# A change to a kernel

A Trainium2 kernel in raw Bass. Each change is traced through the code before it is run; then its result is given, and at the end why.

## The inputs

From the reference program:

~~~python
D_MODEL = 1024
BATCH = 1
SEQ = 1024
DEPTH = 1
DEC_BATCH = 8
DEC_SEQ = 4
PAST_LEN = 2048
PAGE_SIZE = 128
HEAD_DIM = 64
A_HEADS = 8
A_WIDTH = A_HEADS * HEAD_DIM
B_HEADS = 8
B_KV_HEADS = 2
B_GROUP = B_HEADS // B_KV_HEADS
B_WIDTH = B_HEADS * HEAD_DIM
B_KV_WIDTH = B_KV_HEADS * HEAD_DIM
MIX_WIDTH = A_WIDTH + B_WIDTH
DECAY_LORA = 64
ICLR_LORA = 64
GATE_LORA = 128
SHIFT_W = 3 * A_WIDTH + DECAY_LORA + ICLR_LORA + GATE_LORA
IN_W = SHIFT_W + B_WIDTH + 2 * B_KV_WIDTH
WINDOW = 128
ATTN_BLOCK = 128
N_GROUPS = 4
EXPERTS_PER_GROUP = 4
N_EXPERTS = N_GROUPS * EXPERTS_PER_GROUP
TOP_K_INNER = 2
EXPERT_FF = 512
MOE_BLOCK = 128
RMS_EPS = 1e-6
LNX_EPS = 64e-5
DECAY_OFFSET = 0.5
kernel_name = "hymba_rwkv7_swa_sink_hiermoe_step"
~~~

The reference program's inputs, by name, type and shape:

~~~text
x_prompt: float32 [1, 1024, 1024]
x_sample: float32 [8, 4, 1024]
state_rwkv: float32 [1, 8, 8, 64, 64]
state_shift: float32 [1, 8, 1792]
cache_win_k: float32 [1, 8, 128, 2, 64]
cache_win_v: float32 [1, 8, 128, 2, 64]
norm_mix_g: float32 [1, 1024]
w_in: float32 [1, 1024, 2560]
mu_shift: float32 [1, 1792]
w_decay0: float32 [1, 512]
w_decay_up: float32 [1, 64, 512]
w_iclr0: float32 [1, 512]
w_iclr_up: float32 [1, 64, 512]
w_gate_up: float32 [1, 128, 512]
k_k: float32 [1, 512]
k_a: float32 [1, 512]
r_k: float32 [1, 8, 64]
lnx_g: float32 [1, 512]
lnx_b: float32 [1, 512]
attn_sink: float32 [1, 8]
attn_norm_g: float32 [1, 512]
w_out: float32 [1, 1024, 1024]
norm_ffn_g: float32 [1, 1024]
w_route_group: float32 [1, 1024, 4]
b_route_group: float32 [1, 4]
w_route_expert: float32 [1, 1024, 16]
b_route_expert: float32 [1, 16]
w_exp_gate: float32 [1, 16, 1024, 512]
w_exp_up: float32 [1, 16, 1024, 512]
w_exp_down: float32 [1, 16, 512, 1024]
norm_final_g: float32 [1024]
~~~

## The kernel

This version passes the check below. Parts that the changes do not touch are left out, as marked.

~~~python
import numpy as np
import concourse.bass as bass
from concourse import mybir
from contextlib import ExitStack
F32 = mybir.dt.float32
I32 = mybir.dt.int32
U8 = mybir.dt.uint8
ALU = mybir.AluOpType
ACT = mybir.ActivationFunctionType
AX = mybir.AxisListType
P = 128
D = 1024
KB = D // P
SEQ = 1024
# ... lines 15 to 29 left out
HP = AH // 2
# ... lines 31 to 47 left out
LV = 6
CH = 64
NC = SEQ // CH
NB_ = 2
JB = NT // NB_
DECAY = float(np.exp(-0.5))
RMS_EPS, LNX_EPS = 1e-6, 64e-5
LOG_EXP = "natural_log_exp_and_others"
SRC_BLOCK = [14, 15, 16, 17, 4, 5, 6, 7, 0, 1, 2, 3, 8, 9, 10, 11, 18, 19, 12, 13]
Q_, KK_, VV_, LORA, GD = 0, 16, 17, 18, 19
K_, R_, V_ = (lambda hp: 4 + hp), (lambda hp: 8 + hp), (lambda hp: 12 + hp)
ORDER = [KK_, VV_, 0, 1, 2, 3, LORA] + [f(hp) for hp in range(HP) for f in (K_, V_, R_)] + [GD]
THIRDS = [(0, 0), (1, 0), (0, 1), (1, 1), (0, 2), (1, 2)] + [(n, g) for n in range(2, 20) for g in range(3)]
ARENA = 20 * W + KB * W + HP * W1 + 15504
SEMS = """vecs_in shift_in x0 x1 x2 x3 sumsq ms_ok std_ok h_ok hT_ps hT_ok vec_ps vec_ok w0 w1 w2 p_ps p_ok
# ... lines 63 to 69 stand in the diff
ln_ok fs_pe fs_dve fs_act f_mean f_yc f_sq f_var f_std f_gate f_sc f_mx wo_in x2_in g_in g_ps g_x2 g_lt g_lt_ok g_lg
h2o0 h2o1 hot hot_ps i_ok n_rounds
t1_ok smp4_ok lg_ok
xa_ps xa_ok xb_ps xb_ok gu_ps sl_ok ac_ok ya_ps yo_act yo_dve yst0 yst1 wd0 wd1 passed s_ok dve_r xg0 xg1 xq0 xq1
fin xs_in fo_out fn_act fn_dve """
SORT_W = 4 * NE + 2 * NE + 1
def constants():
    i = np.arange(P)
    ident = np.eye(P)
    head_ones = (i[:, None] // HD == i[None, :] // HD) * 1.0
    strict = (i[:, None] < i[None, :]) * 1.0
    r, k = i % CH, np.arange(CH)
    m64 = np.concatenate([r[:, None] < k[None, :], r[:, None] <= k[None, :]], axis=1) * 1.0
    eye64 = np.tile(np.eye(HD), (2, 1))
# ... lines 84 to 87 left out
    table = np.concatenate([ident, head_ones, head_ones / HD, strict, m64, eye64, ones, iota, tokid, tokid <= TOK, TOK + i[:, None] + 1, 4 * (TOK + P + i[:, None] % 32 + 1), i[:, None] // 32 - 4, i[:, None] % 32 == np.arange(32)[None, :]], axis=1)
    levels = []
    for lv in range(LV):
        m = 1 << lv
        low = (k[:, None] // (2 * m) == k[None, :] // (2 * m)) & (k[:, None] % (2 * m) >= m) & (k[None, :] % (2 * m) < m)
        levels += [np.tile(low, (2, 1)), np.tile(low.T, (2, 1))]
# ... lines 94 to 117 left out
TABLE = ["ident", "head_ones", "head_mean", "strict", "m64", "eye64", "ones", "iota", "tokid", "valid", "spareA", "spareB", "quarter", "stack"]
TABLE_W = dict(ident=P, head_ones=P, head_mean=P, strict=P, m64=P, eye64=HD, ones=P, iota=CAP, tokid=NT + 1, valid=NT + 1, spareA=1, spareB=1, quarter=1, stack=32)
VECS = ["norm_mix_g", "mu_shift", "w_decay0", "w_iclr0", "k_k", "k_a", "r_k", "lnx_g", "lnx_b", "attn_norm_g", "norm_ffn_g"]
VEC_ROWS = [8, 14, 4, 4, 4, 4, 4, 4, 4, 4, 8]
def program(nc, i, o):
    ctx = ExitStack()
    with ctx:
# ... lines 125 to 129 left out
        at, T = 0, {}
        for n in TABLE:
            T[n] = table[:, at:at + TABLE_W[n]]
            at += TABLE_W[n]
        ident = T["ident"]
        level = sb("level", [P, 2 * LV * CH], U8)
# ... lines 136 to 166 left out
        levelf = part(KN0 + P, 2 * LV * CH)
# ... lines 168 to 175 left out
        NBT = [part(a + W1, SEQ) for a in kn]
# ... lines 177 to 203 left out
        D_ = {}
        for n, a in (("Vt", C0), ("Bt", C0 + 1024), ("ZG", C0 + 2048), ("TT", C0 + 4096), ("LB", WR0), ("LK", WR0 + 2048), ("M", WR0 + 4096)):
            D_[n] = part(a, 2048 if n in ("ZG", "LB", "LK", "M") else 1024)
        assert C0 + 5120 <= WR0
        Kt = pT[:, LORA, 0:1024].rearrange("p (b j c) -> p b j c", b=NB_, j=JB)
        Vt, Bt = (D_[n].rearrange("p (b j c) -> p b j c", b=NB_, j=JB) for n in ("Vt", "Bt"))
        ZG, M, LB, LK = (D_[n].rearrange("p (b u j c) -> p b u j c", b=NB_, u=2, j=JB) for n in ("ZG", "M", "LB", "LK"))
        TT = D_["TT"].rearrange("p (b h t) -> p b h t", b=NB_, h=2 * JB)
        TLU = D_["M"].rearrange("p (b a h t) -> p b a h t", b=NB_, a=2, h=2 * JB)
        TL, U = TLU[:, :, 0], TLU[:, :, 1]
        so1 = sb("so1", [HD, P])
        Sout = [part(C0 + 5120, P)[0:HD], so1[:, :], D_["TT"][0:HD, 0:P], D_["TT"][0:HD, P:2 * P]]
# ... lines 216 to 314 left out
        for n, k in (("stackP", 32), ("key", 16), ("above", 16), ("t32", 32), ("cp", 16), ("capE", 16), ("ct", 18),
# ... lines 316 to 340 left out
        ps = ctx.enter_context(nc.psum_tensor("ps", [P, 8, 512], F32))
# ... lines 342 to 359 left out
        def row(h):
            return slice(h % 2 * HD, (h % 2 + 1) * HD)
        def chunk(c):
            return slice(c * CH, (c + 1) * CH)
        def nth(hp, b, lv, levels):
            return NB_ * levels * hp + NB_ * (lv - 1) + b + 1
        def z_of(hp):
            return pT[:, K_(hp), 1:1 + SEQ]
# ... lines 368 to 380 left out
        def _(sp):
# ... lines 382 to 432 left out
            for gp in range(GRP // 2):
                sp.dma_start(sinkb[:, 4 * gp:4 * gp + 4].rearrange("p (v n) -> p v n", v=BKV), i["attn_sink"].rearrange("o (v g n) -> o g v n", v=BKV, n=2)[:, gp].to_broadcast([P, BKV, 2])).then_inc(s["bias_in"], 16)
            for kv in range(BKV):
                sp.dma_start(sinks[:, kv:kv + 1], sink[kv * GRP:(kv + 1) * GRP][:, None, None].to_broadcast([GRP, NS, 1])).then_inc(s["bias_in"], 16)
# ... lines 437 to 441 left out
            for n, (dst, src) in enumerate((("cache_win_k_sample", "cache_win_k"), ("cache_win_v_sample", "cache_win_v"))):
                flat = lambda ap: ap[0].rearrange("b t v d -> b t (v d)")
                sp.dma_start(flat(o[dst])[:, 0:WIN - DT, :], flat(i[src])[:, DT:, :]).then_inc(s["win_out"], 16)
                sp.dma_start(flat(o[dst])[:, WIN - DT:, :], kvnew[:, n * P:(n + 1) * P]).then_inc(s["win_out"], 16)
# ... lines 446 to 463 left out
            sp.wait_ge(s["scaled"], 2 * HP)
# ... lines 465 to 490 left out
            sp.wait_ge(s["ryl_ok"], NB_ * HP)
# ... lines 492 to 502 left out
            sp.dma_start(gffn, i["norm_ffn_g"].to_broadcast([P, D])).then_inc(s["g_in"], 16)
# ... lines 504 to 506 left out
            sp.dma_start(rbias[:, 0:NG], i["b_route_group"].to_broadcast([P, NG])).then_inc(s["g_in"], 16)
            sp.dma_start(rbias[:, NG:NG + NE], i["b_route_expert"].to_broadcast([P, NE])).then_inc(s["g_in"], 16)
# ... lines 509 to 519 left out
            sp.dma_start(gfin, i["norm_final_g"][None, :].to_broadcast([P, D])).then_inc(s["shift_in"], 16)
# ... lines 521 to 598 left out
        def piece(p):
            return slice(p * 512, (p + 1) * 512)
# ... lines 601 to 606 left out
        def _(pe):
# ... lines 608 to 642 left out
            def lora(hp):
                c = slice(hp * P, (hp + 1) * P)
# ... lines 645 to 659 left out
            def kk_norm(hp):
                pe.wait_ge(s["kk_sq"], hp + 1)
                pe.wait_ge(s["gates_ok"], 2 * hp + 2)
                for g, (a, m) in enumerate(G3B):
                    last = pe.matmul(ps[:, 2 + g, 0:m], T["head_ones"], tD[:, a:a + m], start=True, stop=True)
                last.then_inc(s["kk_ps"], 1)
            def bonus(hp):
                pe.wait_ge(s["bonus_in"], hp + 1)
                for g, (a, m) in enumerate(G3B):
                    last = pe.matmul(ps[:, 5 + g, 0:m], T["head_ones"], tB[:, a:a + m], start=True, stop=True)
# ... lines 670 to 735 left out
            def s_scores(kv):
                r = slice(kv * HD, (kv + 1) * HD)
# ... lines 738 to 755 left out
            def s_out():
                pe.wait_ge(s["sa_act"], 7)
                for kv in range(BKV):
                    r = slice(kv * HD, (kv + 1) * HD)
# ... lines 760 to 802 left out
            QUAD = ((0, 0), (1, 1), (0, 1), (1, 0))
            SQUARE = ((0, 0), (1, 0), (0, 1), (1, 1))
            SWAP = ((0, 0), (0, 1), (1, 1), (1, 0))
            def r_turn(hp, b):
                m = 2 * hp + b
                if m == 0:
                    pe.wait_ge(s["scaled"], 2)
# ... lines 810 to 814 left out
                for n, src in enumerate((v_of(hp), z_of(hp), KBT[hp], NBT[hp])):
                    for j in range(JB):
                        last = pe.transpose(ps[:, 4 * b + n, j * P:(j + 1) * P], src[:, (JB * b + j) * P:(JB * b + j + 1) * P], ident)
                    last.then_inc(s["rt_ps"], 1)
            def r_left(hp, b):
                m = 2 * hp + b
                for n, L in enumerate((NBT, KBT)):
                    pe.wait_ge(s["rt_act"], 3 * m + 2 * n + 1)
                    pe.wait_ge(s["rt_dve"], m + 1)
                    for j in range(JB):
                        for e, u in QUAD:
                            ct = chunk(2 * (JB * b + j) + e)
# ... lines 827 to 843 stand in the diff
                                         start=True, stop=True)
                last.then_inc(s["rg_ps"], 1)
# ... lines 846 to 852 stand in the diff
                    for e, u in SQUARE:
                        last = pe.matmul(ps[row(e ^ u), 4 * b + u, j * CH:(j + 1) * CH], LB[row(e), b, u, j, 0:CH], TL[row(e), b, JB * u + j, :],
                                         start=True, stop=True)
                last.then_inc(s["ru_ps"], 1)
            def r_x(hp, b, lv):
                pe.wait_ge(s["ru_ok"], nth(hp, b, lv, LV - 1))
                pe.wait_ge(s["tr_own"], nth(hp, b, lv, LV - 1))
                pe.wait_ge(s["tr_ok"], nth(hp, b, lv, LV - 1))
                for j in range(JB):
                    for e, u in SWAP:
                        r, h = row(e ^ u), JB * u + j
                        last = pe.matmul(ps[row(e), 4 * b + u, (JB + j) * CH:(JB + j + 1) * CH], TT[r, b, h, :], U[r, b, h, :], start=True, stop=True)
                last.then_inc(s["rx_ps"], 1)
            def r_xt(hp, b):
                pe.wait_ge(s["ru_ok"], nth(hp, b, LV - 1, LV - 1))
                pe.wait_ge(s["tr_own"], nth(hp, b, LV - 1, LV - 1))
                pe.wait_ge(s["tr_ok"], nth(hp, b, LV - 1, LV - 1))
                for h in range(2 * JB):
                    for e in range(2):
                        last = pe.matmul(ps[row(e), 4 * b + 2, h * CH:(h + 1) * CH], U[row(e), b, h, :], TT[row(e), b, h, :], start=True, stop=True)
                last.then_inc(s["rxt_ps"], 1)
            def r_m(hp, b):
                m = 2 * hp + b
                pe.wait_ge(s["rg_ok"], m + 1)
                pe.wait_ge(s["rxt_ok"], m + 1)
                for j in range(JB):
                    for e, u in SWAP:
                        r = row(e ^ u)
                        last = pe.matmul(ps[row(e), 4 * b + u, j * P:(j + 1) * P], TT[r, b, JB * u + j, :], ZG[r, b, u, j, :], start=True, stop=True)
                last.then_inc(s["rm_ps"], 1)
            def both(b, u, j):
                first = C0 + 1024 + (b * JB + j) * P + u * HD
                second = WR0 + ((b * 2 + u) * JB + j) * P + CH
                return part(first, 2 * (second - first)).rearrange("p (a c) -> p a c", a=2)[:, :, 0:CH]
# ... lines 887 to 892 stand in the diff
                    pe.wait_ge(s["f_mx"], 1)
                for j in range(JB):
                    for e, u in QUAD:
                        out = ps[row(u), 4 * b + 2 + e, :].rearrange("p (a j t) -> p a j t", a=2, j=JB)[:, :, j]
                        last = pe.matmul(out, M[row(e), b, u, j, 0:HD], both(b, u, j)[row(e)], start=True, stop=True)
                last.then_inc(s["rra_ps"], 1)
            def r_s(hp, b):
                pe.wait_ge(s["rm_ok"], 4 * hp + 2 * b + 2)
                for j in range(JB):
                    for e, u in QUAD:
                        pe.matmul(ps[row(u), 4 * b + e, j * CH:(j + 1) * CH], Kt[row(e), b, j, row(u)], Vt[row(e), b, j, row(u)],
                                  start=True, stop=False, skip_group_check=True)
                    for e, u in QUAD:
                        last = pe.matmul(ps[row(u), 4 * b + e, j * CH:(j + 1) * CH], Bt[row(e), b, j, row(u)], M[row(e), b, u, j, HD:],
                                         start=False, stop=True, skip_group_check=True)
                last.then_inc(s["rs_ps"], 1)
            def r_local(hp, b):
                m = 2 * hp + b
                pe.wait_ge(s["re_ok"], 2 * m + 2)
                for j in range(JB):
                    for e, u in QUAD:
                        pe.matmul(ps[row(u), 4 * b + 2 + e, j * CH:(j + 1) * CH], Vt[row(e), b, j, row(u)], LK[row(e), b, u, j, CH:],
                                  start=True, stop=False, skip_group_check=True)
                    for e, u in QUAD:
                        last = pe.matmul(ps[row(u), 4 * b + 2 + e, j * CH:(j + 1) * CH], M[row(e), b, u, j, HD:], LB[row(e), b, u, j, CH:],
                                         start=False, stop=True, skip_group_check=True)
                last.then_inc(s["ryl_ps"], 1)
            def r_step(hp, c):
                if c == 1:
                    pe.wait_ge(s["rs_ok"], 2 * hp + 2)
                    pe.wait_ge(s["re_ok"], 4 * hp + 4)
                    if hp + 1 < HP:
                        pe.wait_ge(s["rg_ok"], 2 * hp + 4)
# ... lines 926 to 929 left out
                for u in range(2):
                    last = pe.matmul(ps[row(u), 7, 0:HD], z_of(hp)[row(u), chunk(c)], NBT[hp][row(u), chunk(c - 1)], start=True, stop=True)
                last.then_inc(s["rsc_ps"], 1)
            def r_read(hp):
# ... lines 934 to 938 left out
                for c in range(1, NC):
                    for u in range(2):
                        last = pe.matmul(ps[row(u), 3 + c % 2 * 4, c // 2 * CH:(c // 2 + 1) * CH], NBT[hp][row(u), chunk(c - 1)], r_of(hp)[row(u), chunk(c)],
                                         start=True, stop=True)
                last.then_inc(s["ryy_ps"], 1)
            def b_sums(n, g):
                if g == 0:
                    pe.wait_ge(s["f_sq"], n + 1)
                    if n == 0:
                        pe.wait_ge(s["rg_ok"], 1)
                    elif n == 2:
                        pe.wait_ge(s["f_mx"], 1)
                        pe.wait_ge(s["rg_ok"], 3)
                last = pe.matmul(ps[:, 3, :], T["ones"], osq[:, g, :], start=(n % 2 == 0 and g == 0), stop=(n % 2 == 1 and g == 1))
# ... lines 953 to 960 left out
            def sf_turn(h, bank):
                pe.wait_ge(s["rsb_ok"], (NC - 1) * (h + 1))
                if h < HP - 2:
                    pe.wait_ge(s["rg_ok"], 2 * (h + 2) + 1)
                pe.transpose(ps[0:HD, bank, 0:P], NBT[h][:, chunk(NC - 1)], ident).then_inc(s["sf_ps"], 1)
            def g_mean(h, p, bank):
# ... lines 967 to 971 left out
                pe.matmul(ps[:, bank, :], T["head_mean"], YT[h][:, piece(p)], start=True, stop=True).then_inc(s["f_mean"], 1)
            def g_var(h, p, bank):
# ... lines 974 to 976 left out
                pe.matmul(ps[:, bank, :], T["head_mean"], gsq[:, piece(p)], start=True, stop=True).then_inc(s["f_var"], 1)
# ... lines 978 to 989 left out
            def y_mean():
                pe.wait_ge(s["fs_act"], 1)
                pe.matmul(ps[:, 6, 0:P], T["head_mean"], yS.rearrange("p h t -> p (h t)"), start=True, stop=True).then_inc(s["fs_pe"], 1)
            def y_var():
                pe.wait_ge(s["fs_act"], 2)
                pe.matmul(ps[:, 6, 0:P], T["head_mean"], gsqS, start=True, stop=True)
                for g in range(GRP):
                    pe.matmul(ps[:, 6, P:P + NS], T["ones"], osqS[:, g * NS:(g + 1) * NS], start=(g == 0), stop=(g == GRP - 1))
# ... lines 998 to 1008 left out
            def early_fill(hp, lv):
                h = hp - 2
                if hp == 0 and lv in (2, 3):
                    b_sums(lv - 2, 0)
                elif hp == 1 and lv in (1, 2):
                    b_sums(lv + 1, 0)
                elif hp >= 2 and lv == 1:
                    sf_turn(h, 3)
# ... lines 1017 to 1025 left out
                    if lv <= 2:
                        g_mean(h, lv - 1, 3)
                    elif lv == 3:
                        g_var(h, 0, 3)
                    elif lv == 4:
                        g_gate(h, 0, 3)
                    elif lv == 5:
                        g_var(h, 1, 3)
            for hp in range(HP):
# ... lines 1035 to 1050 stand in the diff
                        early_fill(hp, lv)
                        r_u(hp, 1, lv)
                    if lv < LV - 1:
                        r_x(hp, 0, lv)
                    else:
                        r_xt(hp, 0)
                    step(hp, c + 1)
                    late_fill(hp, lv)
                    if lv < LV - 1:
# ... lines 1060 to 1063 left out
                for b in range(NB_):
# ... lines 1065 to 1073 left out
                for b in range(NB_):
                    r_ra(hp, b)
                r_s(hp, 1)
                for b in range(NB_):
# ... lines 1078 to 1168 left out
            def logits(q):
# ... lines 1170 to 1174 left out
                pe.matmul(ps[0:n, 3, t * 20:(t + 1) * 20], lT[:, q % 2, 0:n], T["stack"][:, 0:20], start=True, stop=True, skip_group_check=True).then_inc(s["g_lg"], 1)
# ... lines 1176 to 1228 left out
            pe.matmul(ps[:, 6, 0:1], rt_["OHs"][:, 0:P], T["ones"][:, 0:1], start=True, stop=True).then_inc(s["r_pe"], 1)
            pe.matmul(ps[:, 7, 0:NTT * NE], T["strict"], rt_["OHs"], start=True, stop=False)
            pe.wait_ge(s["r_act"], 3)
            pe.wait_ge(s["shift_in"], 64)
            pe.matmul(ps[:, 7, 0:NTT * NE], tcol.to_broadcast([P, P]), rt_["tot"], start=False, stop=True).then_inc(s["r_pe"], 1)
            pe.matmul(ps[:, 4, 0:NTT * NE], T["ones"], rt_["OHs"], start=True, stop=True).then_inc(s["r_pe"], 1)
# ... lines 1235 to 1293 left out
            def one_round(r, later):
# ... lines 1295 to 1301 left out
                if not later:
                    pick = T["stack"][:, FIRST:FIRST + 2]
# ... lines 1304 to 1317 left out
                if not later:
                    pe.matmul(ps[:, 2, 16:32], eown[0:2 * NE].to_broadcast([2 * NE, P]), st_["stackP"][0:2 * NE, 0:NE], start=True, stop=True)
                    pe.matmul(ps[:, 2, 32:48], st_["cown"][0:2 * NE].to_broadcast([2 * NE, P]), st_["stackP"][0:2 * NE, 0:NE], start=True, stop=True)
                    pe.matmul(ps[:, 2, 48:64], st_["capown"].to_broadcast([P, P]), ident[:, 0:NE], start=True, stop=True).then_inc(s["r_pe"], 1)
# ... lines 1322 to 1349 left out
        def _(act):
# ... lines 1351 to 1356 left out
            def evict(q):
# ... lines 1358 to 1364 left out
                act.copy(pT[:, pos, a:a + m], ps[:, q % 2, 0:m]).then_inc(s["p_ok"], 1)
                if n >= 6 and g == 2:
                    act.wait_ge(s["p_ok"], q + 1)
                    c = SRC_BLOCK[pos]
                    act.copy(pT[:, pos, 1 + SEQ:W:DT + 1], shT[:, c * DB:(c + 1) * DB]).then_inc(s["prev_ok"], 1)
# ... lines 1370 to 1372 left out
            def gates(hp):
                act.wait_ge(s["lora_ps"], hp + 1)
                if hp:
                    act.wait_ge(s["scaled"], 2 * hp)
# ... lines 1377 to 1400 left out
            def smp_copy(hp):
                for n in range(2):
# ... lines 1403 to 1405 left out
                    act.copy(smp[:, 3 * n:3 * n + 3, :], ps[0:NP5, 2 + n, 0:3 * P].rearrange("p (a c) -> p a c", a=3)).then_inc(s["smp_ok"], 1)
                act.wait_ge(s["ptail_ps"], hp + 1)
                for n, f in enumerate((K_, R_, V_)):
                    c = SRC_BLOCK[f(hp)]
                    last = act.copy(shout[:, c * P:(c + 1) * P], ps[0:1 + DB, 4, n * P:(n + 1) * P])
                last.then_inc(s["ptail_ok"], 1)
            def v_turned():
                act.wait_ge(s["sa_pe"], 1)
                act.copy(vtok.rearrange("p c d -> p (c d)").rearrange("p (b c) -> p b c", b=2), ps[:, 2:4, :])
                act.copy(klast, ps[:, 4, 0:P])
                act.copy(kvnew, ps[0:NS, 4, P:3 * P]).then_inc(s["sa_act"], 1)
# ... lines 1417 to 1424 left out
            def a_turned(u):
# ... lines 1426 to 1430 left out
                act.copy(pt[:, kv, :, first:, :], ps[:, 4:6, :].rearrange("p b (h k q) -> p (b h) k q", h=2, k=2)[:, :, first:, :]).then_inc(s["pt_ok"], 1)
            def a_store(t):
                act.wait_ge(s["ob_ps"], t + 1)
                act.copy(pT[:, Q_:Q_ + GRP, 1 + t * P:1 + (t + 1) * P], ps[:, 6, :].rearrange("p (g q) -> p g q", g=GRP)).then_inc(s["ob_ok"], 1)
            def s_cached(n):
                act.wait_ge(s["sa_pe"], 2 + n)
                act.copy(kcT[:, 4 * n:4 * n + 4, :].rearrange("p b k -> p (b k)"), ps[:, 7, :]).then_inc(s["sa_act"], 1)
            def s_scored(kv):
                act.wait_ge(s["sa_pe"], 4 + kv)
                act.copy(sst0[:, kv * P:(kv + 1) * P], ps[:, 7, 0:P])
                act.copy(sst1[:, kv * P:(kv + 1) * P], ps[0:NS, 7, P:2 * P]).then_inc(s["sa_act"], 1)
# ... lines 1442 to 1446 left out
            def s_turned():
                act.wait_ge(s["sa_pe"], 7)
                act.copy(spk0, ps[:, 7, 0:2 * P])
                act.copy(spk1, ps[0:NS, 7, 2 * P:4 * P]).then_inc(s["sa_act"], 1)
            def s_store():
                act.wait_ge(s["sa_pe"], 8)
                act.copy(qs[:, :], ps[:, 7, 0:P]).then_inc(s["sa_act"], 1)
# ... lines 1454 to 1474 left out
            act.copy(vecs[:, :], ps[:, 7, 0:sum(VEC_ROWS)]).then_inc(s["vec_ok"], 1)
            for t in range(1, 5):
                norm(t)
            for h in range(120):
# ... lines 1479 to 1483 left out
                elif h == 15:
                    act.wait_ge(s["vec_ps"], 2)
                    act.copy(shT[:, :], ps[:, 7, P:P + 14 * DB]).then_inc(s["vec_ok"], 1)
# ... lines 1487 to 1515 left out
            def sf_copy(h, bank):
                act.wait_ge(s["sf_ps"], h + 1)
                act.copy(Sout[h], ps[0:HD, bank, 0:P]).then_inc(s["sf_ok"], 1)
# ... lines 1519 to 1528 left out
            def y_copy():
                act.wait_ge(s["fs_pe"], 1)
                act.copy(yS.rearrange("p h t -> p (h t)"), ps[:, 6, 0:P]).then_inc(s["fs_act"], 1)
                act.activation(osqS, qs[:, :], ACT.Square)
            def y_square():
                act.wait_ge(s["fs_dve"], 1)
                act.activation(gsqS, yS.rearrange("p h t -> p (h t)"), ACT.Square).then_inc(s["fs_act"], 1)
            def y_log():
                act.wait_ge(s["fs_pe"], 3)
                act.activation(grsS[:, 0:P], ps[:, 6, 0:P], ACT.Ln, bias=eps[:, 1:2])
                act.activation(grsS[:, P:P + NS], ps[:, 6, P:P + NS], ACT.Ln, scale=1.0 / (BH * HD), bias=eps[:, 0:1]).then_inc(s["fs_act"], 1)
# ... lines 1540 to 1552 stand in the diff
                act.copy(ZG[:, b, :, :, HD:], ps[:, 4 * b + 2:4 * b + 4, 0:JB * CH].rearrange("p u (j c) -> p u j c", j=JB)).then_inc(s["rg_ok"], 1)
            def first_fill(hp, lv):
                h = hp - 2
                if hp >= 2:
                    if lv == 2:
                        g_square(h, 0)
                    elif lv == 3:
                        g_square(h, 1)
            def second_fill(hp, lv):
# ... lines 1562 to 1567 left out
                elif hp == 1:
# ... lines 1569 to 1572 left out
                    elif lv == 5:
                        act.wait_ge(s["ptail_ps"], HP + 1)
                        act.copy(shout2, ps[0:1 + DB, 3, 0:2 * P]).then_inc(s["ptail_ok"], 1)
# ... lines 1576 to 1578 left out
            for hp in range(HP):
                for b in range(NB_):
                    m = 2 * hp + b
                    if hp:
                        act.wait_ge(s["ryl_ps"], m - 1)
                    for n, dst in ((0, Vt), (2, Kt), (3, Bt)):
                        act.wait_ge(s["rt_ps"], 4 * m + n + 1)
                        act.copy(dst[:, b].rearrange("p j c -> p (j c)"), ps[:, 4 * b + n, :]).then_inc(s["rt_act"], 1)
                for b in range(NB_):
                    m = 2 * hp + b
# ... lines 1589 to 1608 stand in the diff
                    act.wait_ge(s["rm_ps"], m + 1)
                    for u in range(2):
                        act.copy(M[:, b, u].rearrange("p j c -> p (j c)"), ps[:, 4 * b + u, :]).then_inc(s["rm_ok"], 1)
                if hp == 1:
                    act.wait_ge(s["mixed"], 14)
                    act.activation(sgd, sgd, ACT.Sigmoid).then_inc(s["lora_act"], 1)
                    act.preload_act_table_set(LOG_EXP)
                for b in range(NB_):
                    m = 2 * hp + b
                    act.wait_ge(s["ryl_ps"], m + 1)
                    act.copy(by_chunk(YT[hp], b), ps[:, 4 * b + 2:4 * b + 4, 0:JB * CH].rearrange("p e (j t) -> p e j t", j=JB)).then_inc(s["ryl_ok"], 1)
# ... lines 1620 to 1637 left out
            def square_half(q, j):
# ... lines 1639 to 1641 left out
                if q == 0 and j == 0:
                    act.wait_ge(s["ryl_ok"], NB_ * HP)
# ... lines 1644 to 1655 left out
            def first_turned(q):
                n = toks(OUT[q])
                act.wait_ge(s["hT_ps"], 2 * NTT + 2 * q + 1)
                if q >= 2:
                    act.wait_ge(s["g_lt"], q - 1)
                act.copy(h2T[:, q % 2, 0:4, 0:n], ps[:, 2, 0:4 * n].rearrange("p (k c) -> p k c", k=4)).then_inc(s["hT_ok"], 1)
            def routed(q):
# ... lines 1663 to 1666 left out
                act.copy(lT[:, q % 2, 0:n], ps[:, 7, 0:n]).then_inc(s["g_lt_ok"], 1)
            def sample_out(q):
                act.wait_ge(s["g_ps"], 2 * q + 1)
                for j in range(4):
                    last = act.copy(smp4[j], ps[j * NS:(j + 1) * NS, 4 * (q % 2), 0:256])
# ... lines 1672 to 1675 left out
            first_turned(0)
# ... lines 1677 to 1680 left out
            first_turned(1)
# ... lines 1682 to 1684 left out
            first_turned(2)
# ... lines 1686 to 1689 left out
            first_turned(3)
            routed(3)
            first_turned(4)
# ... lines 1693 to 1695 left out
            for q in (6, 7):
                square_half(q, 0)
                first_turned(q - 1)
# ... lines 1699 to 1702 left out
            first_turned(7)
            routed(7)
            first_turned(8)
# ... lines 1706 to 1713 left out
            act.copy(tcol, ps[:, 6, 0:1]).then_inc(s["r_act"], 1)
            act.wait_ge(s["hot_ps"], 1)
            act.copy(slotsF, ps[:, 5, 0:CAP]).then_inc(s["r_act"], 1)
            def turned(g, a):
                for j in range(2):
                    act.wait_ge(s["xa_ps"], 2 * g + (j + 1))
                    act.copy(xgT[:, a, 4 * j:4 * j + 4, 0:P], ps[:, j, :].rearrange("p (k c) -> p k c", k=4)).then_inc(s["xa_ok"], 1)
# ... lines 1721 to 1798 left out
        def _(dve):
# ... lines 1800 to 1823 left out
            def x_turned(t):
# ... lines 1825 to 1827 left out
                for j in range(2):
# ... lines 1829 to 1832 left out
                    if t < NT:
                        dve.tensor_tensor(dst, src, g[:, :, None].to_broadcast([P, 4, n]), ALU.mult).then_inc(s["hT_ok"], 1)
# ... lines 1835 to 1846 left out
            def prepare(hp):
# ... lines 1848 to 1854 left out
                if hp:
                    dve.wait_ge(s["scaled"], 2 * hp - 1)
                for c in range(NT):
                    last = dve.tensor_tensor_scan(tE[:, c * P:(c + 1) * P], T["ones"], tA[:, c * P:(c + 1) * P], 0.0, ALU.mult, ALU.add)
                link(last)
                c3 = tE[:, 0:SEQ].rearrange("p (c t) -> p c t", t=CH)
                link(dve.tensor_copy(gam[:, 0, hp, :], c3[:, :, CH // 2 - 1]))
                link(dve.tensor_tensor(c3, c3, gam[:, 0, hp, :][:, :, None].to_broadcast([P, NC, CH]), ALU.subtract))
                dve.tensor_copy(gam[:, 1, hp, :], c3[:, :, CH - 1])
# ... lines 1864 to 1881 left out
                def scaled_rows():
                    dve.wait_ge(s["exps"], 4 * hp + 4)
                    dve.tensor_tensor(NBT[hp], tC[:, 0:SEQ], PINV[hp], ALU.mult)
# ... lines 1885 to 1927 left out
            def a_norm(u):
# ... lines 1929 to 1934 left out
                dve.tensor_tensor(pn[:, :, a:], sc[:, b, :, a:], ast[:, 56 + 4 * b:60 + 4 * b][:, :, None].to_broadcast([P, GRP, 2 * P - a]), ALU.mult).then_inc(s["p_norm"], 1)
# ... lines 1936 to 1942 left out
            def s_norm():
# ... lines 1944 to 1946 left out
                dve.tensor_tensor(ssc, ssc, ast[:, 44:46][:, :, None].to_broadcast([P, 2, 160]), ALU.mult).then_inc(s["sa_dve"], 1)
# ... lines 1948 to 1962 left out
                prepare(hp)
            def lm(lv, tr, n):
                k = 2 * lv + tr
                return level[:, k * CH:(k + 1) * CH][:, None, :].to_broadcast([P, n, CH])
            m64 = T["m64"][:, None, :].to_broadcast([P, JB, P])
            def r_turned(hp, b):
                m = 2 * hp + b
                dve.wait_ge(s["rt_ps"], 4 * m + 2)
                zt = ps[:, 4 * b + 1, :].rearrange("p (j u c) -> p j u c", j=JB, u=2)
# ... lines 1972 to 2002 stand in the diff
            def r_xt_in(hp, b):
                dve.wait_ge(s["rxt_ps"], 2 * hp + b + 1)
                dve.copy_predicated(TT[:, b], lm(LV - 1, 1, 2 * JB), ps[:, 4 * b + 2, :].rearrange("p (h t) -> p h t", t=CH)).then_inc(s["rxt_ok"], 1)
            def r_stepped(hp, c):
                dve.wait_ge(s["rsc_ps"], (NC - 1) * hp + c)
                st = NBT[hp][:, chunk(c)]
                dve.scalar_tensor_tensor(st, ps[:, 7, 0:HD], gamma[:, hp, c:c + 1], st, ALU.mult, ALU.add).then_inc(s["rsb_ok"], 1)
            def r_reads(hp):
                dve.wait_ge(s["ryl_ok"], 2 * hp + 2)
# ... lines 2012 to 2017 left out
            def r_outer(hp, b):
# ... lines 2019 to 2023 left out
                dve.tensor_tensor(by_chunk(z_of(hp), b), src[:, 0], T["eye64"][:, None, None, :].to_broadcast([P, 2, JB, HD]), ALU.add).then_inc(s["re_ok"], 1)
            def r_states(hp, b):
# ... lines 2026 to 2028 left out
                dve.tensor_tensor(by_chunk(NBT[hp], b), ps[:, 4 * b:4 * b + 2, 0:JB * CH].rearrange("p e (j t) -> p e j t", j=JB),
                                  g[:, :, :, None].to_broadcast([P, 2, JB, HD]), ALU.mult).then_inc(s["rs_ok"], 1)
# ... lines 2031 to 2084 left out
                    elif lv == 4:
                        g_final(h, 0, 3)
            dve.wait_ge(s["level_ok"], 2)
            dve.wait_ge(s["gamma_ok"], 1)
            for hp in range(HP):
                r_turned(hp, 0)
                if hp == 0:
                    dve.wait_ge(s["prev_ok"], 14)
                    dve.tensor_copy(tails[:, SRC_BLOCK[GD], :], pT[:, GD, SEQ:W:DT + 1]).then_inc(s["tails_ok"], 1)
# ... lines 2094 to 2109 stand in the diff
                        r_x_in(hp, 0, lv)
                    else:
                        r_xt_in(hp, 0)
                    stepped(hp, c + 1)
                    if lv < LV - 1:
                        r_transpose(hp, 0, lv)
                        r_x_in(hp, 1, lv)
                    else:
                        r_xt_in(hp, 1)
                    stepped(hp, c + 2)
# ... lines 2120 to 2125 stand in the diff
                for f in (r_outer, r_states):
                    for b in range(NB_):
                        f(hp, b)
            for c in range(1, NC):
                r_stepped(HP - 1, c)
                if c in (4, 5):
                    g_center(2, c - 4, 7 - c)
                elif c == 6:
                    y_center()
# ... lines 2135 to 2241 left out
            wide = lambda ap, k: ap[:, :, None].to_broadcast([P, NTT, k])
            lg = lgs
            first4 = T["iota"][:, 0:4][:, None, :].to_broadcast([P, NTT, 4])
# ... lines 2245 to 2258 left out
            link(dve.tensor_tensor(pr, le, by("ohg", 4)[:, :, :, None].to_broadcast([P, NTT, NG, EPG]), ALU.mult))
# ... lines 2260 to 2262 left out
            link(dve.tensor_tensor(by("ohg", 4), by("ohg", 4), wide(T["valid"], 4), ALU.mult))
# ... lines 2264 to 2269 left out
            for name, oh in (("OH1", oh1), ("OH2", oh2)):
                O = X[name].rearrange("p (t g j) -> p t g j", t=NTT, g=NG)
                link(dve.tensor_tensor(O, by("ohg", 4)[:, :, :, None].to_broadcast([P, NTT, NG, EPG]),
                                       oh[:, :, None, :].to_broadcast([P, NTT, NG, EPG]), ALU.mult))
# ... lines 2274 to 2279 left out
            for k, name in enumerate(("OH1", "OH2")):
                ks = slice(k * NTT, (k + 1) * NTT)
                dve.tensor_tensor(OHX[:, ks, 0], by(name, NE), wide(T["tokid"], NE), ALU.mult)
# ... lines 2283 to 2285 left out
            for k, name in enumerate(("OH1", "OH2")):
                ks = slice(k * NTT, (k + 1) * NTT)
# ... lines 2288 to 2310 left out
            def one_round(r, later):
# ... lines 2312 to 2316 left out
                for a, b in HOTS:
                    n = b - a
                    dve.tensor_tensor(hot[:, a:b, :], T["iota"][:, None, :].to_broadcast([P, n, CAP]), X["rk"][:, a:b][:, :, None].to_broadcast([P, n, CAP]),
                                      ALU.is_equal).then_inc(s["hot"], 1)
                if not later:
# ... lines 2322 to 2329 left out
                    link(dve.tensor_tensor(by4x4(st_["above"]), by4x4(st_["key"]), st_["least"][:, :, None].to_broadcast([P, NG, EPG]), ALU.is_equal))
# ... lines 2331 to 2338 left out
                    link(dve.tensor_scalar(st_["qf"], ps[:, 6, 40:41], float(TQ), T["quarter"], ALU.mult, ALU.add))
# ... lines 2340 to 2346 left out
                dve.scalar_tensor_tensor(slots, T["iota"], st_["capown"], ps[:, 5, 0:CAP], ALU.is_lt, ALU.mult).then_inc(s["hot"], 1)
# ... lines 2348 to 2350 left out
                again(dve.tensor_scalar(X["u16"], ps[:, 6, 0:NE], float(TQ), T["quarter"], ALU.mult, ALU.add))
# ... lines 2352 to 2354 left out
                again(dve.tensor_scalar(X["t16"], ps[:, 7, 0:NE], 0.0, T["spareA"], ALU.is_equal, ALU.mult))
# ... lines 2356 to 2361 left out
                again(dve.tensor_scalar(X["cnt"], ps[:, 6, 0:NE], 0.0, T["spareB"], ALU.is_equal, ALU.mult))
# ... lines 2363 to 2369 left out
                if not later:
# ... lines 2371 to 2375 left out
                    for k, name in enumerate(("OH1", "OH2")):
                        ks = slice(k * NTT, (k + 1) * NTT)
                        link(dve.tensor_tensor(by("prod", NE), by(name, NE), st_["capE"][:, None, :].to_broadcast([P, NTT, NE]), ALU.mult))
                        link(dve.tensor_reduce(st_["ct"][:, ks], by("prod", NE), AX.X, ALU.add))
                def rounds_needed():
                    more = X["rank"][:, 0:(ROUNDS - 1) * NE].rearrange("p (j e) -> p j e", e=NE)
                    over = st_["over"][:, 0:ROUNDS - 1]
                    link(dve.tensor_tensor(more, T["iota"][:, 1:ROUNDS][:, :, None].to_broadcast([P, ROUNDS - 1, NE]),
                                           caps[:, 0:NE][:, None, :].to_broadcast([P, ROUNDS - 1, NE]), ALU.mult))
                    link(dve.tensor_tensor(more, st_["cp"][:, None, :].to_broadcast([P, ROUNDS - 1, NE]), more, ALU.is_gt))
# ... lines 2386 to 2391 left out
                again(dve.tensor_tensor(X["rk"], X["rk"], st_["ct"], ALU.subtract))
# ... lines 2393 to 2457 left out
        def _(pool):
# ... lines 2459 to 2462 left out
            for hp in range(HP):
                pool.wait_ge(s["bonus_in"], hp + 1)
                pool.wait_ge(s["exps"], 4 * hp + 3)
                pool.tensor_tensor(r_of(hp), r_of(hp), tE[:, 0:SEQ], ALU.mult).then_inc(s["scaled"], 1)
                pool.wait_ge(s["kbt_ok"], hp + 1)
                pool.tensor_tensor(z_of(hp), tD[:, 0:SEQ], tA[:, 0:SEQ], ALU.mult).then_inc(s["scaled"], 1)
# ... lines 2469 to 2482 left out
            for t in range(DT):
                row = lambda a: svv[:, t, a, :][:, None, :].to_broadcast([P, HD // 2, HD])
                link(pool.tensor_tensor(stm, sst, row(0), ALU.mult))
                pool.tensor_tensor(sst, sst, row(3), ALU.mult)
                sum_keys(ssa[:, :, None])
                link(pool.tensor_tensor(stm, row(1), ssa[:, :, None].to_broadcast([P, HD // 2, HD]), ALU.mult))
                link(pool.tensor_tensor(sst, sst, stm, ALU.add))
                v = svv[:, t, 5, 0:HD // 2]
                link(pool.tensor_tensor(stm, row(2), v[:, :, None].to_broadcast([P, HD // 2, HD]), ALU.mult))
                link(pool.tensor_tensor(sst, sst, stm, ALU.add))
                link(pool.tensor_tensor(stm, sst, row(4), ALU.mult))
                sum_keys(sy[:, t, :, None])
            pool.nop().then_inc(s["sr_ok"], 1)
            pool.wait_ge(s["ryl_ok"], NB_ * HP)
# ... lines 2497 to 2500 left out
            pool.tensor_tensor(wr32[:, :, 0:NG + NE], wr32[:, :, 0:NG + NE], V["norm_ffn_g"][:, :, None].to_broadcast([P, KB, NG + NE]), ALU.mult).then_inc(s["g_in"], 1)
# ... lines 2502 to 2605 left out
~~~

## The check

Each version is built for the chip and then run in the instruction-level simulator with its race detector on. The run must end, and the outputs must be finite and agree with the reference within bounds. A version can fail by a data race, a semaphore race, a deadlock, NaN or inf, wrong values, a read of memory that it has not written, or a refusal by the build. The simulator fills memory that was never written with NaN and refuses most reads of bytes that still belong to an earlier tile. The race detector takes semaphore waits and drains, with what follows from them, as order. Queue order serves between TensorE's matmuls and transposes, except in the row-tile case below; on another engine it does not order a compute instruction's write after an earlier compute instruction's read, whatever the distance. It also counts as data races, when nothing orders them, two engines on one PSUM bank and 32-partition quadrant, reads included; two matmuls from different row tiles of one tiling mode into one bank and quadrant; and two Pool instructions in which different Q7 cores both read or both write the same 16 partitions, the cores being counted from each operand's start partition. A wait on an engine's compute instruction covers its earlier compute instructions. Most reads of SBUF or PSUM bytes last written under another tensor's name are refused, padding included.

## Change 1, to the kernel above

~~~diff
--- before.py
+++ after.py
@@ -63,7 +63,7 @@
 prev_ok dve mixed lora_act lora_ps gates_ok kk_sq kk_ps kk_ms kk_std bonus_in bonus_ps exps scaled
 kbt_ok blk_done tails_ok ptail_ps ptail_ok win_out ptail_out smp_ps smp_ok cum_ok
 kvs_ok bias_in level_ok sc_ps sc_ok m_ok e_ok p_norm pt_ps pt_ok ob_ps ob_ok gamma_ok
-rt_ps rt_act rt_dve r_eye rl_ps rl_ok rc_ps rc_ok rg_ps rg_ok ru_ps ru_ok rx_ps rx_ok rxt_ps rxt_ok rm_ps rm_ok
+rt_ps rt_act rt_dve r_eye rl_ps rl_act rl_ok lm_ok rg_ps rg_ok ru_ps ru_ok rx_ps rx_ok rxt_ps rxt_ok rm_ps rm_ok
 rra_ps re_ok rs_ps rs_ok ryl_ps ryl_ok rsc_ps rsb_ok ryy_ps ry_ok sf_ps sf_ok
 sa_pe sa_act sa_dve tr_swap tr_own tr_ok r_dve r_act r_pe
 sv_out sv_in pool sr_ok sy_out st_out
@@ -827,17 +827,9 @@
                             last = pe.matmul(ps[row(e), 4 * b + 2 * n + u, j * P:(j + 1) * P], L[hp][row(u), ct], zr_of(hp)[row(u), :, ct],
                                              start=True, stop=True)
                     last.then_inc(s["rl_ps"], 1)
-            def r_cross(hp, b):
-                m = 2 * hp + b
-                pe.wait_ge(s["rl_ok"], 4 * m + 2)
-                for j in range(JB):
-                    for e, u in QUAD:
-                        ct = chunk(2 * (JB * b + j) + e)
-                        last = pe.matmul(ps[row(e), 4 * b + u, j * CH:(j + 1) * CH], z_of(hp)[row(u), ct], NBT[hp][row(u), ct], start=True, stop=True)
-                last.then_inc(s["rc_ps"], 1)
             def r_gain(hp, b):
                 m = 2 * hp + b
-                pe.wait_ge(s["rl_ok"], 4 * m + 4)
+                pe.wait_ge(s["rl_ok"], 4 * hp + b + 3)
                 for j in range(JB):
                     for e, u in SQUARE:
                         last = pe.matmul(ps[row(e ^ u), 4 * b + 2 + u, j * CH:(j + 1) * CH], LK[row(e), b, u, j, 0:CH], Vt[row(e), b, j, row(u)],
@@ -846,7 +838,8 @@
             def r_u(hp, b, lv):
                 m = 2 * hp + b
                 if lv == 1:
-                    pe.wait_ge(s["rc_ok"], m + 1)
+                    pe.wait_ge(s["rl_act"], m + 1)
+                    pe.wait_ge(s["tr_own"], nth(hp, b, 1, LV - 1))
                 else:
                     pe.wait_ge(s["rx_ok"], nth(hp, b, lv - 1, LV - 2))
                 for j in range(JB):
@@ -887,6 +880,7 @@
             def r_ra(hp, b):
                 m = 2 * hp + b
                 pe.wait_ge(s["rm_ok"], 2 * m + 2)
+                pe.wait_ge(s["lm_ok"], m + 1)
                 if hp:
                     pe.wait_ge(s["ry_ok"], hp)
                 else:
@@ -1035,16 +1029,14 @@
                 for f in (r_turn, r_left):
                     for b in range(NB_):
                         f(hp, b)
-                r_cross(hp, 0)
-                r_gain(hp, 0)
                 for lv in range(1, LV):
                     c = 3 * (lv - 1) + 1
                     r_u(hp, 0, lv)
                     if lv == 1:
-                        r_cross(hp, 1)
+                        r_gain(hp, 0)
+                        r_u(hp, 1, lv)
+                        early_fill(hp, lv)
                         r_gain(hp, 1)
-                        early_fill(hp, lv)
-                        r_u(hp, 1, lv)
                         step(hp, c)
                     else:
                         step(hp, c)
@@ -1540,13 +1532,24 @@
             def y_exp():
                 act.wait_ge(s["fs_act"], 3)
                 act.activation(grsS, grsS, ACT.Exp, scale=-0.5).then_inc(s["fs_act"], 1)
+            def left_raw(hp, b):
+                act.wait_ge(s["rl_ok"], 4 * hp + b + 1)
+                act.copy(LB[:, b].rearrange("p u j c -> p u (j c)"), ps[:, 4 * b:4 * b + 2, :]).then_inc(s["rl_act"], 1)
+            def first_turned(hp, b):
+                act.wait_ge(s["rl_ok"], 4 * hp + b + 1)
+                flat = lambda ap: ap.rearrange("p j t -> p (j t)")
+                for e in range(2):
+                    act.copy(flat(TT[row(e), b, JB:2 * JB, :]), flat(U[row(1 - e), b, JB:2 * JB, :]))
+                act.copy(flat(TT[:, b, 0:JB, :]), flat(U[:, b, 0:JB, :])).then_inc(s["tr_ok"], 1)
             def swap_rows(hp, b, lv):
-                act.wait_ge(s["tr_swap"], nth(hp, b, lv + 1, LV - 1))
+                act.wait_ge(s["tr_swap"], nth(hp, b, lv, LV - 2))
                 for e in range(2):
                     last = act.copy(TT[row(e), b, JB:2 * JB, :].rearrange("p j t -> p (j t)"), ps[row(1 - e), 4 * b + 2, 0:JB * CH])
                 last.then_inc(s["tr_ok"], 1)
             def u_out(hp, b, lv):
                 act.wait_ge(s["ru_ps"], nth(hp, b, lv, LV - 1))
+                if lv == 1:
+                    act.wait_ge(s["tr_ok"], nth(hp, b, 1, LV - 1))
                 act.copy(U[:, b].rearrange("p (u j) t -> p u (j t)", u=2), ps[:, 4 * b:4 * b + 2, 0:JB * CH]).then_inc(s["ru_ok"], 1)
             def gained(hp, b):
                 act.wait_ge(s["rg_ps"], 2 * hp + b + 1)
@@ -1589,20 +1592,27 @@
                     if m == 0:
                         act.wait_ge(s["scaled"], 2 * HP)
                         act.wait_ge(s["mixed"], 14)
-                    act.copy(TL[:, b], T["eye64"][:, None, :].to_broadcast([P, 2 * JB, CH])).then_inc(s["r_eye"], 1)
+                    act.copy(U[:, b], T["eye64"][:, None, :].to_broadcast([P, 2 * JB, CH])).then_inc(s["r_eye"], 1)
                 if hp == 1:
                     b_square(2)
-                gained(hp, 0)
+                left_raw(hp, 0)
+                first_turned(hp, 0)
+                left_raw(hp, 1)
                 for lv in range(1, LV):
-                    swap_rows(hp, 0, lv - 1)
+                    if lv > 1:
+                        swap_rows(hp, 0, lv - 1)
                     u_out(hp, 0, lv)
+                    if lv == 1:
+                        first_turned(hp, 1)
+                        gained(hp, 0)
                     first_fill(hp, lv)
+                    if lv > 1:
+                        swap_rows(hp, 1, lv - 1)
+                    u_out(hp, 1, lv)
                     if lv == 1:
                         gained(hp, 1)
                         if hp >= 2:
                             sf_copy(hp - 2, 3)
-                    swap_rows(hp, 1, lv - 1)
-                    u_out(hp, 1, lv)
                     second_fill(hp, lv)
                 for b in range(NB_):
                     m = 2 * hp + b
@@ -1972,31 +1982,38 @@
                 dve.tensor_copy(ZG[:, b, 0, :, 0:HD], zt[:, :, 0])
                 dve.tensor_copy(ZG[row(1), b, 1, :, 0:HD], zt[row(0), :, 1])
                 dve.tensor_copy(ZG[row(0), b, 1, :, 0:HD], zt[row(1), :, 1]).then_inc(s["rt_dve"], 1)
-            def r_masked(hp, b, n):
+            def r_paired(hp, b):
                 m = 2 * hp + b
-                if m == 0 and n == 0:
-                    dve.wait_ge(s["scaled"], 2 * HP)
-                dve.wait_ge(s["rl_ps"], 2 * m + n + 1)
+                dve.wait_ge(s["r_eye"], m + 1)
+                dve.wait_ge(s["rl_ps"], 2 * m + 1)
+                src = ps[:, 4 * b:4 * b + 2, :].rearrange("p u (j c) -> p u j c", j=JB)[:, :, :, 0:CH]
+                dve.copy_predicated(U[:, b].rearrange("p (u j) t -> p u j t", u=2), lm(0, 1, 2 * JB).rearrange("p (u j) t -> p u j t", u=2), src).then_inc(s["rl_ok"], 1)
+            def r_first(hp, b):
+                dve.wait_ge(s["rl_ok"], 4 * hp + b + 1)
                 for u in range(2):
-                    src = ps[:, 4 * b + 2 * n + u, :].rearrange("p (j c) -> p j c", j=JB)
-                    dve.tensor_tensor((LB, LK)[n][:, b, u], src, m64, ALU.mult).then_inc(s["rl_ok"], 1)
-            def r_crossed(hp, b):
-                dve.wait_ge(s["r_eye"], 2 * hp + b + 1)
-                dve.wait_ge(s["rc_ps"], 2 * hp + b + 1)
+                    hs = slice(JB * u, JB * (u + 1))
+                    last = dve.transpose(TL[:, b, hs, :].rearrange("p j t -> p (j t)"), U[:, b, hs, :].rearrange("p j t -> p (j t)"))
+                last.then_inc(s["tr_own"], 1)
+            def r_masked(hp, b):
+                dve.wait_ge(s["rl_ps"], 2 * (2 * hp + b) + 2)
                 for u in range(2):
-                    last = dve.copy_predicated(TL[:, b, JB * u:JB * (u + 1), :], lm(0, 0, JB), ps[:, 4 * b + u, 0:JB * CH].rearrange("p (j c) -> p j c", j=JB))
-                last.then_inc(s["rc_ok"], 1)
+                    src = ps[:, 4 * b + 2 + u, :].rearrange("p (j c) -> p j c", j=JB)
+                    last = dve.tensor_tensor(LK[:, b, u], src, m64, ALU.mult)
+                last.then_inc(s["rl_ok"], 1)
+            def r_reaching(hp, b):
+                m = 2 * hp + b
+                dve.wait_ge(s["rl_act"], m + 1)
+                x = LB[:, b, :, :, CH:]
+                dve.tensor_tensor(x, x, T["m64"][:, None, None, CH:].to_broadcast([P, 2, JB, CH]), ALU.mult).then_inc(s["lm_ok"], 1)
             def r_x_in(hp, b, lv):
                 dve.wait_ge(s["rx_ps"], nth(hp, b, lv, LV - 2))
                 dve.copy_predicated(TL[:, b].rearrange("p (u j) t -> p u j t", u=2), lm(lv, 0, 2 * JB).rearrange("p (u j) t -> p u j t", u=2),
                                     ps[:, 4 * b:4 * b + 2, JB * CH:].rearrange("p u (j t) -> p u j t", t=CH)).then_inc(s["rx_ok"], 1)
             def r_transpose(hp, b, lv):
-                if lv == 0:
-                    dve.wait_ge(s["rc_ok"], 2 * hp + b + 1)
+                dve.wait_ge(s["rx_ok"], nth(hp, b, lv, LV - 2))
+                dve.wait_ge(s["tr_ok"], nth(hp, b, lv, LV - 1))
+                if lv == 1:
                     dve.wait_ge(s["rg_ok"], 2 * hp + b + 1)
-                else:
-                    dve.wait_ge(s["rx_ok"], nth(hp, b, lv, LV - 2))
-                    dve.wait_ge(s["tr_ok"], nth(hp, b, lv, LV - 1))
                 flat = lambda ap, u: ap[:, b, JB * u:JB * (u + 1), :].rearrange("p j t -> p (j t)")
                 dve.transpose(ps[:, 4 * b + 2, 0:JB * CH], flat(TL, 1)).then_inc(s["tr_swap"], 1)
                 dve.transpose(flat(TT, 0), flat(TL, 0)).then_inc(s["tr_own"], 1)
@@ -2094,16 +2111,16 @@
                     mix_part(GD, tB, GD_CUT - 1, W1, W1, GD_CUT - 2).then_inc(s["mixed"], 1)
                     dve.tensor_copy(bv0s, BV[0][:, SEQ:W1])
                 r_turned(hp, 1)
-                r_masked(hp, 0, 0)
-                r_masked(hp, 0, 1)
-                r_crossed(hp, 0)
-                r_masked(hp, 1, 0)
-                r_transpose(hp, 0, 0)
-                r_masked(hp, 1, 1)
-                r_crossed(hp, 1)
+                r_paired(hp, 0)
+                r_first(hp, 0)
+                r_paired(hp, 1)
+                r_first(hp, 1)
+                r_masked(hp, 0)
+                r_masked(hp, 1)
                 for lv in range(1, LV):
                     c = 3 * (lv - 1) + 1
-                    r_transpose(hp, 1, lv - 1)
+                    if lv > 1:
+                        r_transpose(hp, 1, lv - 1)
                     stepped(hp, c)
                     early_norm(hp, lv)
                     if lv < LV - 1:
@@ -2120,6 +2137,9 @@
                     late_norm(hp, lv)
                 if hp >= 2:
                     g_scale(hp - 2, 1, 3)
+                for b in range(NB_):
+                    r_reaching(hp, b)
+                if hp >= 2:
                     g_final(hp - 2, 1, 3)
                 if hp:
                     r_reads(hp - 1)
~~~

### Trace

**1. Hunks, in order.**
- SEMS: `rc_ps rc_ok` go; `rl_act` and `lm_ok` come. The count is unchanged.
- PE: `r_cross` goes. `r_gain` waits `rl_ok` 4hp+b+3. `r_u` at level 1 waits `rl_act` and `tr_own`. `r_ra` also waits `lm_ok`. Level 1 issues u0, gain0, u1, early_fill, gain1.
- ACT: `left_raw` (banks 4b, 4b+1 to LB) and `first_turned` (U to TT) are new. `swap_rows` is renumbered to LV-2. `u_out` gets a self wait at level 1. Eye goes to U instead of TL, and the loop is reordered.
- DVE: `r_paired`, `r_first`, a `r_masked` for LK only, and `r_reaching` in place on LB. `r_transpose` has no level 0.

**2. Is the algebra kept?** `r_left` with n=0 gives ps[row(e), 4b+u, j*P+t] = sum N[:,i] z[:,t], which is the transpose of the old `r_cross` product on the same rows and banks. U starts as eye and takes that product under `lm(0, 1)` = low.T. So U is the transpose of the old TL. At level 0 (m=1) entries stay within 2x2 blocks, so the VectorE transpose, which the Trainium skill's VectorE page describes as independent 32x32 blocks, gives TL exactly. TT was the transpose of TL, with rows swapped for u=1. `first_turned` copies U directly for heads 0:JB and `U[row(1 - e)...]` into `TT[row(e)...]` for JB:2*JB. The layouts agree.

**3. Does an unmasked LB[..., 0:CH] in `r_u` corrupt the inverse?** At level lv, T is block diagonal with m-blocks and exact zeros elsewhere. The block kept by `lm(lv, 0)` is T22·A21·T11, and A21 lies wholly below the diagonal, where the mask was 1. The other products meet exact zeros. They must be finite: exponents are taken about the chunk midpoint (`gam[:, 0]` subtracted), and the old mask multiply already needed finite raw values. The last level masks with `lm(LV-1, 1)` in the same way. Values hold.

**4. Half CH: of LB.** `both` reads it at offset `+ CH`, and `r_local` reads `LB[..., CH:]`; both need the mask. `r_reaching` multiplies by `T["m64"][:, None, None, CH:]`, the r<=k half. `r_ra(hp, b)` waits `lm_ok` m+1. In the printed order `r_ra` for both b comes before `r_s(hp, 1)` and `r_local` sits in the later part; `r_local` also waits `re_ok`, which `r_outer` raises on DVE after `r_reaching`. `r_reaching` waits `rl_act`, so ACT's write has landed. Its bytes are disjoint from the 0:CH columns read by `r_u`. The 3-free-dim broadcast has the same form as the `r_outer` operand with eye64.

**5. Counts of `rl_ok`.** DVE issues paired0, paired1, masked0, masked1: 4hp+1 to 4hp+4. For hp=0, `left_raw(0,0)` waits 1, `left_raw(0,1)` waits 2, and the gains wait 3 and 4. For hp=3 they are 13, 14, 15, 16. One engine makes every increment.

**6. Counts of `tr_own`, `tr_swap`, `tr_ok`.** `tr_own` gets first0, first1, then T(0,1), T(1,1) and so on to level 4: five per (hp,b). `nth(hp,b,1,5)` is 10hp+b+1 (first); level 2 at hp=0, b=0 is 3 = T(0,1). `tr_swap` now comes four times; `swap_rows(hp,0,1)` waits 8hp+1, and the last, `swap_rows(3,1,4)`, waits 24+6+2=32, the total. `tr_ok` order on ACT is first0, first1, swap(0,1), swap(1,1), ...; `r_x` at level 2 waits 3 for b=0, which is swap(0,1). All agree.

**7. PSUM banks, level 1.** Does `r_paired` (DVE) meet `left_raw` (ACT) on banks 4b, 4b+1? ACT waits `rl_ok` 4hp+b+1, the increment of that very `r_paired`. Does `r_u` overwrite raw data? It waits `rl_act` m+1. `r_left` with n=1 and `r_masked` use banks 4b+2, 4b+3, and `r_gain` waits for the masked read. `r_transpose` at lv=1 writes bank 4b+2, which holds the gain: `if lv == 1: dve.wait_ge(s["rg_ok"], 2 * hp + b + 1)` orders it after `gained`. Different row tiles: for a given output row r and bank u, `r_u` and `r_x` both use row tile r^u, and the `r_left` to `r_u` change is separated by waits.

**8. Bank 3 with early_fill moved ahead of gain1.** At hp=1, `b_sums(2, 0)` waits `rg_ok` 3 = gained(1,0). At hp>=2, `sf_turn` waits 2hp+1, the same. `gained(hp, 0)` needs only `r_gain(hp, 0)`, issued earlier on PE. gain1 uses banks 6 and 7. `r_step` at c=1 uses bank 7 and waits `rg_ok` 2(hp-1)+4 = 2hp+2 if `step` steps the previous pair; the body of `step` is left out.

**9. Deadlock through level 1.** ACT: raw0, first0, raw1, u_out0, first1, gained0, u_out1, gained1. PE: u0, gain0, u1, fill, gain1, step. DVE reaches masked1 without any PE work beyond `r_left`, and needs `r_eye` only, which ACT issues before `left_raw`. u_out0 needs u0, which needs raw0 and first0 of DVE. gained1 needs gain1, which needs gained0 only if a fill waits on it, and gained0 comes earlier on ACT. Then stepped(hp,1) can go. No cycle appears. `f_mx` in `b_sums(2)` was already required by `r_ra` of hp=0.

**10. SBUF reuse of U, TL, TT, LB, LK.** U and TL alias M. Eye for pair hp follows the ACT waits `ryl_ps` m-1, so at b=1 every PE reader of the previous M, LB and LK is finished. DVE's writes follow `r_eye`, which carries that order, and for m=0 also carries the removed `scaled` 2*HP wait. TT's previous readers `r_m` are covered by ACT's `rm_ps` wait.

Could `u_out` at level 1 overwrite U under `r_first` or `first_turned`? PE waited on `tr_own` before `ru_ps`, covering DVE. For ACT's own earlier read, queue order would not do; `if lv == 1: act.wait_ge(s["tr_ok"], nth(hp, b, 1, LV - 1))` closes it. `r_x_in` writes TL after `rx_ps`, which follows `r_u` and `tr_own`. `r_transpose` overwrites TT heads 0:JB after `rx_ok` and `tr_ok`. `swap_rows` overwrites the rest after `tr_swap`, which follows `rx_ok`.

**11. Same-engine reads.** `r_first` reads U after its own `rl_ok` wait. `r_transpose` reads TL after `rx_ok`. LB's next write by ACT follows `ryl_ps`, which follows `lm_ok`.

**12. Names and legality.** ACT now has two `first_turned` definitions. The first is called only inside the hp loop, which runs before the later `def first_turned(q)` rebinds the name. ACT copies across partition halves start at 0 or 64 with one input. The predicated copy has the form of `r_x_in`.

**13. Weighing.** No fault is found. The riskiest new access is `u_out` writing U at level 1 after the ACT and DVE reads; the `tr_ok` self wait and `tr_own` in `r_u` close it. Residual risk sits in the left-out fill and step lines. The forecast is a pass.

Verdict before the run: it passes the check (chance of passing: 87 in 100).

### Result

The version passed the check. It also gave the right result on a Trainium2 chip.

## Why change 1 passed

A near version failed with a data race:

~~~text
PsumBankConflict: PSUM bank conflict (core 0): DVE READ(ps) and the earlier Activation READ(ps) both use PSUM bank 0, partitions 0-31, and nothing orders them: the earlier instruction is Activation instruction #280 and engine DVE is only synchronized with Activation instructions through #278.
Prior Instruction I-10385 : ACT TensorCopy wait:S[rl_ps]>=1 out=[dt.float32@arena_set+29820:[[49580, 128], [1, 1024]]] in=[dt.float32@ps_set:[[4096, 128], [1, 1024]]]  update:S[rl_act]++1
[cut]
~~~

From that version to this one (the hunks that bear on the fault; 8 others are left out):

~~~diff
--- before.py
+++ after.py
@@ -1534,13 +1533,9 @@
                 act.wait_ge(s["fs_act"], 3)
                 act.activation(grsS, grsS, ACT.Exp, scale=-0.5).then_inc(s["fs_act"], 1)
-            def left_raw(hp, b, n):
-                act.wait_ge(s["rl_ps"], 2 * (2 * hp + b) + n + 1)
-                src = ps[:, 4 * b + 2 * n:4 * b + 2 * n + 2, :]
-                if n == 0:
-                    act.copy(LB[:, b].rearrange("p u j c -> p u (j c)"), src).then_inc(s["rl_act"], 1)
-                else:
-                    act.copy(LK[:, b, :, :, CH:], src.rearrange("p u (j c) -> p u j c", j=JB)[:, :, :, CH:]).then_inc(s["rl_act"], 1)
+            def left_raw(hp, b):
+                act.wait_ge(s["rl_ok"], 4 * hp + b + 1)
+                act.copy(LB[:, b].rearrange("p u j c -> p u (j c)"), ps[:, 4 * b:4 * b + 2, :]).then_inc(s["rl_act"], 1)
             def first_turned(hp, b):
-                act.wait_ge(s["rl_ok"], 2 * (2 * hp + b) + 1)
+                act.wait_ge(s["rl_ok"], 4 * hp + b + 1)
                 flat = lambda ap: ap.rearrange("p j t -> p (j t)")
                 for e in range(2):
@@ -1995,21 +1990,20 @@
                 dve.copy_predicated(U[:, b].rearrange("p (u j) t -> p u j t", u=2), lm(0, 1, 2 * JB).rearrange("p (u j) t -> p u j t", u=2), src).then_inc(s["rl_ok"], 1)
             def r_first(hp, b):
-                dve.wait_ge(s["rl_ok"], 2 * (2 * hp + b) + 1)
+                dve.wait_ge(s["rl_ok"], 4 * hp + b + 1)
                 for u in range(2):
                     hs = slice(JB * u, JB * (u + 1))
                     last = dve.transpose(TL[:, b, hs, :].rearrange("p j t -> p (j t)"), U[:, b, hs, :].rearrange("p j t -> p (j t)"))
                 last.then_inc(s["tr_own"], 1)
-            def r_strict(hp, b):
-                m = 2 * hp + b
-                dve.wait_ge(s["rl_ps"], 2 * m + 2)
-                src = ps[:, 4 * b + 2:4 * b + 4, :].rearrange("p u (j c) -> p u j c", j=JB)[:, :, :, 0:CH]
-                dve.tensor_tensor(LK[:, b, :, :, 0:CH], src, T["m64"][:, None, None, 0:CH].to_broadcast([P, 2, JB, CH]), ALU.mult).then_inc(s["rl_ok"], 1)
+            def r_masked(hp, b):
+                dve.wait_ge(s["rl_ps"], 2 * (2 * hp + b) + 2)
+                for u in range(2):
+                    src = ps[:, 4 * b + 2 + u, :].rearrange("p (j c) -> p j c", j=JB)
+                    last = dve.tensor_tensor(LK[:, b, u], src, m64, ALU.mult)
+                last.then_inc(s["rl_ok"], 1)
             def r_reaching(hp, b):
                 m = 2 * hp + b
-                dve.wait_ge(s["rl_act"], 2 * m + 2)
-                for L in (LB, LK):
-                    x = L[:, b, :, :, CH:]
-                    last = dve.tensor_tensor(x, x, T["m64"][:, None, None, CH:].to_broadcast([P, 2, JB, CH]), ALU.mult)
-                last.then_inc(s["lm_ok"], 1)
+                dve.wait_ge(s["rl_act"], m + 1)
+                x = LB[:, b, :, :, CH:]
+                dve.tensor_tensor(x, x, T["m64"][:, None, None, CH:].to_broadcast([P, 2, JB, CH]), ALU.mult).then_inc(s["lm_ok"], 1)
             def r_x_in(hp, b, lv):
                 dve.wait_ge(s["rx_ps"], nth(hp, b, lv, LV - 2))
~~~

The easiest place to break is the new second reader of PSUM. `r_paired` (DVE) and `left_raw` (ACT) both read banks 4b and 4b+1, where the passing kernel had only DVE's old `r_masked` reading that product. What keeps them apart is `act.wait_ge(s["rl_ok"], 4 * hp + b + 1)` in `left_raw`. That count is the increment `r_paired(hp, b)` itself makes: 1 and 2 for the first pair, 13 and 14 for the last.

The near version waited there on `rl_ps` only, the matmul's signal, so both readers could start together. The message shows this: an ACT TensorCopy with `wait:S[rl_ps]>=1` and an `rl_act` update, against a DVE read of bank 0, partitions 0-31. The ACT side matches `left_raw(0, 0, 0)`; the DVE instruction is not printed and is likely `r_paired(0, 0)`. Its n=1 copy and `r_strict` shared banks 4b+2 and 4b+3 in the same way, by their waits on `rl_ps` (the message does not name them); now `r_masked` alone reads them before `r_gain`.

The deciding rule stands in the check and in the message. The Trainium skill's PSUM page agrees: ScalarE and VectorE reads of one bank and quadrant collide.

The trace in hindsight. The forecast was right. Step 7 decided it: it asked whether `r_paired` meets `left_raw` on banks 4b and 4b+1 and closed it with the wait on `rl_ok` 4hp+b+1. Step 13 ranked `u_out` as the riskiest access instead; the near version's run shows the PSUM double read was the nearer danger. The recount gives `rl_ok` 13 to 16 for the last pair, five `tr_own` per (hp, b), and a last `tr_swap` wait of 32. Step 8 rested on the left-out body of `step`, and step 4 on the unprinted place of `r_local` and part of `r_outer`; the pass settles these doubts in the simulator.

To carry over. When a change gives a PSUM bank a second reader on another engine, check that one reader waits on the other's completion. A wait on the producing matmul alone leaves two reads that can collide where they share a bank and 32-partition quadrant.
